# A change to a kernel

A Trainium2 kernel in Tile. Each change is traced through the code before it is run; then its result is given, and at the end why.

## The inputs

From the reference program:

~~~python
D_MODEL = 1024
BATCH = 1
SEQ = 256
DEPTH = 1
ATTN_HEAD_DIM = 64
ATTN_Q_HEADS = 16
ATTN_KV_HEADS = 2
ATTN_GROUP = ATTN_Q_HEADS // ATTN_KV_HEADS
ATTN_WIDTH = ATTN_Q_HEADS * ATTN_HEAD_DIM
ATTN_KV_WIDTH = ATTN_KV_HEADS * ATTN_HEAD_DIM
WINDOW = 128
ATTN_BLOCK = 128
HGRN_EXPAND = 128
HGRN_HEADS = D_MODEL // HGRN_EXPAND
HGRN_K = HGRN_EXPAND
HGRN_V = D_MODEL // HGRN_HEADS
HGRN_KEY_WIDTH = HGRN_HEADS * HGRN_K
HGRN_WIDTH = HGRN_HEADS * HGRN_V
CHUNK = 64
FFN_HIDDEN = -(-(8 * D_MODEL) // (3 * 256)) * 256
EPS = 1e-6
NEG_INF = -1e30
IN_SPLITS = (ATTN_WIDTH, ATTN_KV_WIDTH, ATTN_KV_WIDTH,
             HGRN_KEY_WIDTH, HGRN_KEY_WIDTH, HGRN_WIDTH, HGRN_WIDTH,
             D_MODEL, D_MODEL)
IN_WIDTH = sum(IN_SPLITS)
D_MIX = D_MODEL
SSD_WIDTH = D_MIX // 2
ATTN_WIDTH_2 = D_MIX - SSD_WIDTH
SSD_HEAD_DIM = 64
SSD_HEADS = SSD_WIDTH // SSD_HEAD_DIM
SSD_GROUPS = 2
SSD_HPG = SSD_HEADS // SSD_GROUPS
SSD_STATE = 128
SSD_CONV = 4
SSD_CHUNK = CHUNK
def setup_inputs(seed=0):
    out = dict(first_inputs(seed))
    for name, value in second_inputs(seed + 1).items():
        if name != "x":
            out[name + "_2"] = value
    return out
def setup_inputs(seed=0):
    import zlib
    import numpy as np
    out = dict(_drawn_inputs(seed))
    spreads = {}
    factors = {'b_in': 5.032,
     'attn_sinks': 8.0,
     'hgrn_lb_logits': 8.0,
     'hgrn_norm_g': 3.268,
     'norm_mix_w_2': 2.731,
     'ssd_conv_b_2': 8.0,
     'ssd_norm_w_2': 3.632,
     'norm_ffn_w_2': 3.052,
     'd_skip_2': 21.665}
    for name, (base, spread) in spreads.items():
        noise = np.random.default_rng([zlib.crc32(name.encode()), seed]).standard_normal(out[name].shape)
        drawn = base * np.exp(spread * noise) if base else spread * noise
        out[name] = __import__('jax').numpy.asarray(drawn.astype(out[name].dtype))
    for name, factor in factors.items():
        out[name] = (out[name] * factor).astype(out[name].dtype)
    return out
~~~

## The kernel

This version passes the check below. Parts that the changes do not touch are left out, as marked.

~~~python
from collections import defaultdict
import heapq
import einops
import numpy as np
import concourse.bass as bass
import concourse.tile as tile
from concourse import mybir
F32 = mybir.dt.float32
F32R = mybir.dt.float32r
U8 = mybir.dt.uint8
AF = mybir.ActivationFunctionType
ALU = mybir.AluOpType
P = 128
S = 256
D = 1024
KD = D // P
FF = 2816
NFF = FF // P
EPS = 1e-6
RAW = 1040
NRAW, NW, NT2 = 5, 5, 17
T_AQ, T_AK, T_HQ, T_HF, T_HG, T_GA, T_GB = 0, 8, 10, 18, 34, 42, 50
VEC = [
# ... lines 24 to 28 left out
VOFF = {}
# ... lines 30 to 33 left out
NV = _o
ROW = [("sinks", 16), ("dt_bias", 8), ("a_log", 8), ("b_v", 1152), ("c", 1024)]
NR0 = 32
ROFF = {}
_o = 0
# ... lines 39 to 41 left out
NR = _o
NCST = 128 + 128 + 384 + 128
OPT = dict(
# ... lines 45 to 49 left out
LAT = {
# ... lines 51 to 53 left out
TABLE = {AF.Exp: 6, AF.Ln: 6, AF.Sigmoid: 2, AF.Silu: 18}
SET6 = "natural_log_exp_and_others"
PARTS = [list(range(6)), [6, 7]]
class VTile:
    def __init__(self, name, shape, dtype, pool, tag, bufs):
        self.name, self.shape, self.dtype, self.pool, self.tag, self.bufs = name, shape, dtype, pool, tag, bufs
        self.psum = pool == "psum"
        self.real = None
        self.writes, self.reads = [], []
        self.left = 0
        self.live = False
        self.seq = 0
class Ref:
    __slots__ = ("t", "chain", "p0", "p1", "ids")
    def __init__(self, t, chain, p0, p1, ids):
        self.t, self.chain, self.p0, self.p1, self.ids = t, chain, p0, p1, ids
    def __getitem__(self, idx):
        if not isinstance(idx, tuple):
            idx = (idx,)
        a, b = idx[0].start or 0, idx[0].stop
        b = self.p1 - self.p0 if b is None else b
        return Ref(self.t, self.chain + (("i", idx),), self.p0 + a, self.p0 + b, self.ids[(slice(None),) + idx[1:]])
    def rearrange(self, pat, **kw):
        return Ref(self.t, self.chain + (("r", pat, kw),), self.p0, self.p1, einops.rearrange(self.ids, pat, **kw))
    def to_broadcast(self, shape):
        return Ref(self.t, self.chain + (("b", shape),), self.p0, self.p1, self.ids)
    def bitcast(self, dt):
        return Ref(self.t, self.chain + (("c", dt),), self.p0, self.p1, self.ids)
    @property
    def n(self):
        return self.ids.size
    def region(self):
        if self.t.psum:
            return (0, P, 0, 1 << 30)
        return (self.p0, self.p1, int(self.ids.min()), int(self.ids.max()) + 1)
    def real(self):
        x = self.t.real
        for c in self.chain:
            if c[0] == "i":
                x = x[c[1]]
            elif c[0] == "r":
                x = x.rearrange(c[1], **c[2])
            elif c[0] == "b":
                x = x.to_broadcast(c[1])
            else:
                x = x.bitcast(c[1])
        return x
def _real(x):
    return x.real() if isinstance(x, Ref) else x
def _hit(a, b):
    return a[0] < b[1] and b[0] < a[1] and a[2] < b[3] and b[2] < a[3]
class Op:
    __slots__ = ("i", "eng", "dur", "fn", "deps", "succ", "tiles", "key", "table", "ndep", "ready", "start", "end", "nbytes", "cnt", "alts")
class Program:
    def __init__(self, tc):
        self.tc, self.nc = tc, tc.nc
        self.ops = []
        self.T = 0.0
        self.keyfn = None
        self.tags = {}
        self.seqs = defaultdict(int)
    def tile(self, shape, dtype, tag, name, bufs=1, pool="sb"):
        t = VTile(name, list(shape), dtype, pool, tag, bufs)
        assert self.tags.setdefault((pool, tag), bufs) == bufs, (tag, bufs)
        t.seq = self.seqs[pool, tag]
        self.seqs[pool, tag] += 1
        ids = np.arange(int(np.prod(shape[1:])), dtype=np.int32).reshape([1] + list(shape[1:]))
        return Ref(t, (), 0, shape[0], ids)
    def op(self, eng, dur, fn, reads, writes, table=None, key=None, nbytes=0):
        o = Op()
        o.i, o.eng, o.dur, o.fn, o.table, o.nbytes = len(self.ops), eng, dur, fn, table, nbytes
        o.cnt = 1
        o.alts = {eng: (dur, fn, table)}
        deps = set()
        tiles = {}
# ... lines 129 to 135 left out
        for r in writes:
# ... lines 137 to 141 left out
            for j, w in r.t.reads:
                if _hit(g, w):
                    deps.add(j)
            cov = lambda w: g[0] <= w[0] and w[1] <= g[1] and g[2] <= w[2] and w[3] <= g[3]
            r.t.writes = [(j, w) for j, w in r.t.writes if not cov(w)]
            r.t.reads = [(j, w) for j, w in r.t.reads if not cov(w)]
# ... lines 148 to 155 left out
        o.key = key
        if eng == "PE":
            self.T += dur / 1e3
        self.ops.append(o)
        return o
    def act(self, out, in_, func, bias=None, scale=None, accum_out=None, key=None):
        nap = sum(isinstance(x, Ref) for x in (bias, scale))
        dur = out.n * 0.8333 + (51 if in_.t.psum else 93) + 93 * nap + (93 if accum_out is not None else 0)
        reads = [in_] + [x for x in (bias, scale) if isinstance(x, Ref)]
        writes = [out] + ([accum_out] if accum_out is not None else [])
        def fn():
            kw = {}
            if bias is not None:
                kw["bias"] = _real(bias)
            if scale is not None:
                kw["scale"] = _real(scale)
            if accum_out is not None:
                kw["accum_out"] = accum_out.real()
            self.nc.scalar.activation(out.real(), in_.real(), func, **kw)
        return self.op("ACT", dur, fn, reads, writes, TABLE.get(func), key)
    def either(self, out, in_, scale=None, bias=None, func=AF.Copy, key=None):
        o = self.act(out, in_, func, bias=bias, scale=scale, key=key)
        nap = sum(isinstance(x, Ref) for x in (bias, scale))
        dur = out.n * (1.0417 if in_.t.psum else 0.5208) + 68 + 61 * nap
        def f():
            v = self.nc.vector
            if scale is None and bias is None:
                v.tensor_copy(out.real(), in_.real())
            elif bias is None:
                v.tensor_scalar(out=out.real(), in0=in_.real(), scalar1=_real(scale), scalar2=None, op0=ALU.mult)
            elif scale is None:
                v.tensor_scalar(out=out.real(), in0=in_.real(), scalar1=_real(bias), scalar2=None, op0=ALU.add)
            else:
                v.tensor_scalar(out=out.real(), in0=in_.real(), scalar1=_real(scale), scalar2=_real(bias), op0=ALU.mult, op1=ALU.add)
        o.alts["DVE"] = (dur, f, None)
        return o
    def square(self, out, in_, accum_out=None, key=None):
        o = self.act(out, in_, AF.Square, accum_out=accum_out, key=key)
        def f():
            if accum_out is None:
                self.nc.vector.tensor_tensor(out=out.real(), in0=in_.real(), in1=in_.real(), op=ALU.mult)
            else:
                self.nc.vector.scalar_tensor_tensor(
                    out=out.real(), in0=in_.real(), scalar=1.0, in1=in_.real(), op0=ALU.mult, op1=ALU.mult,
                    accum_out=accum_out.real())
        if not in_.t.psum:
            o.alts["DVE"] = (out.n * 1.0417 + 68, f, None)
        return o
    def tt(self, out, in0, in1, op, key=None):
        f = lambda: self.nc.vector.tensor_tensor(out=out.real(), in0=in0.real(), in1=in1.real(), op=op)
        return self.op("DVE", out.n * 1.0417 + 68, f, [in0, in1], [out], key=key)
    def stt(self, out, in0, scalar, in1, op0, op1, accum_out=None, key=None):
        def f():
            kw = {} if accum_out is None else {"accum_out": accum_out.real()}
            self.nc.vector.scalar_tensor_tensor(
                out=out.real(), in0=in0.real(), scalar=_real(scalar), in1=in1.real(), op0=op0, op1=op1, **kw)
        reads = [in0, in1] + ([scalar] if isinstance(scalar, Ref) else [])
        writes = [out] + ([accum_out] if accum_out is not None else [])
        dur = out.n * 1.0417 + 68 + (61 if isinstance(scalar, Ref) else 0)
        return self.op("DVE", dur, f, reads, writes, key=key)
    def ts(self, out, in0, s1, s2, op0, op1=None, key=None):
        def f():
            kw = {} if op1 is None else {"op1": op1}
            self.nc.vector.tensor_scalar(out=out.real(), in0=in0.real(), scalar1=_real(s1), scalar2=_real(s2), op0=op0, **kw)
        sc = [s for s in (s1, s2) if isinstance(s, Ref)]
        dur = out.n * (1.0417 if in0.t.psum else 0.5208) + 68 + 61 * len(sc)
        return self.op("DVE", dur, f, [in0] + sc, [out], key=key)
    def vec(self, dur, fn, reads, writes, key=None):
        return self.op("DVE", dur, fn, reads, writes, key=key)
    def mm(self, out, lhsT, rhs, start, stop, key=None):
        fast = lhsT.t.dtype == F32R
        dur = rhs.n * (0.4167 if fast else 1.6667) + 1
        f = lambda: self.nc.tensor.matmul(out.real(), lhsT.real(), rhs.real(), start=start, stop=stop)
        return self.op("PE", dur, f, [lhsT, rhs], [out], key=key)
    def group(self, calls, key=None):
        dur = sum(c[2].n * 0.4167 + 1 for c in calls)
        def f():
            for out, a, b, start, stop in calls:
                self.nc.tensor.matmul(out.real(), a.real(), b.real(), start=start, stop=stop)
        o = self.op("PE", dur, f, [x for c in calls for x in (c[1], c[2])], [calls[0][0]], key=key)
        o.cnt = len(calls)
        return o
    def batch(self, calls, key=None):
        dur = sum(c[2].n * 1.6667 + 1 for c in calls)
        def f():
            for out, a, b, start, stop in calls:
                self.nc.tensor.matmul(out.real(), a.real(), b.real(), start=start, stop=stop)
        return self.op("PE", dur, f, [x for c in calls for x in (c[1], c[2])], [c[0] for c in calls], key=key)
    def tr(self, out, in_, ident, key=None):
        f = lambda: self.nc.tensor.transpose(out.real(), in_.real(), ident.real())
        return self.op("PE", 107, f, [in_, ident], [out], key=key)
    def dma(self, out, src, nbytes, key=None, eng="SP"):
        reads = [src] if isinstance(src, Ref) else []
        writes = [out] if isinstance(out, Ref) else []
        f = lambda: {"SP": self.nc.sync, "ACT": self.nc.scalar}[eng].dma_start(out=_real(out), in_=_real(src))
        return self.op(eng, 475, f, reads, writes, key=self.T if key is None else key, nbytes=nbytes)
    def schedule(self):
        ops = self.ops
# ... lines 254 to 262 left out
        for o in ops:
            for t in o.tiles:
                left[id(t)] = t.left
                t.live = False
                t.avail = 0.0
        cand = {e: {} for e in ("PE", "ACT", "DVE", "SP", "POOL")}
        def enter(o):
            for e in o.alts:
                cand[e][o.i] = o
# ... lines 272 to 280 left out
        def gate(o):
            g = 0.0
            need = None
            for t in o.tiles:
                if not t.live:
                    k = (t.pool, t.tag)
                    if t.bufs == 1 and t.seq != nxt[k]:
                        return None
                    need = need or defaultdict(int)
# ... lines 290 to 300 left out
        while n_done < len(ops):
# ... lines 302 to 304 left out
            for e, c in cand.items():
# ... lines 306 to 308 left out
                for o in c.values():
# ... lines 310 to 314 left out
                    tb = o.alts[e][2]
                    if tb is not None and tb != table and o.key > cur + ahead:
                        held = True
                        continue
                    r = max(o.ready[e], g, fe)
                    s = o.key
                    if tb is not None and tb != table:
                        s += tp
                    if e != o.eng:
                        z = cur > OPT["split"]
                        if free[o.eng] <= r + (altw if z else OPT["altw1"]) or o.key + (altp if z else OPT["altp1"]) > cur:
                            continue
                    lst.append((s, o.i, r, o))
                    if dmin is None or r < dmin:
                        dmin = r
                if dmin is not None and (best is None or dmin < best[0]):
                    best = (dmin, e, lst)
            if best is None:
                if held and ahead < 1e8:
                    ahead = 1e9
                    continue
# ... lines 336 to 340 left out
            pick = a
            if e != "SP":
                later = [x for x in lst if dmin + 1e-6 < x[2] <= dmin + la and x[2] < dmin + a[3].alts[e][0]]
                if later:
                    b = min(later)
                    if b[0] < a[0] - (b[2] - dmin) / 1e3 * law:
                        pick = b
            _, _, st, o = pick
            o.eng = e
            o.dur, o.fn, o.table = o.alts[e]
            if o.table is not None and o.table != table:
                st = max(st, free[e] + 1283)
                table = o.table
# ... lines 354 to 367 left out
            for x in o.alts:
                del cand[x][o.i]
            if o.cnt > 1 and e == "PE":
                cur = max(cur, o.key)
            order.append(o)
# ... lines 373 to 378 left out
            for j in o.succ:
                x = ops[j]
                x.ndep -= 1
                for xe in x.ready:
                    lat = 0 if e == "SP" else LAT.get((e, xe), 130)
                    x.ready[xe] = max(x.ready[xe], o.end + lat)
                if x.ndep == 0:
                    enter(x)
        self.time = max(o.end for o in ops)
        order.sort(key=lambda o: (o.start, o.i))
        return order
    def emit(self, order, pools):
        nc = self.nc
        table = None
        with self.tc.manual_schedule():
            for o in order:
                for t in o.tiles:
                    if t.real is None:
                        t.real = pools[t.pool].tile(t.shape, t.dtype, tag=t.tag, name=t.name, bufs=t.bufs)
                if o.eng == "ACT" and o.table is not None and o.table != table:
                    table = o.table
                    if table == 6:
                        nc.scalar.preload_act_table_set(SET6)
                o.fn()
def record(pr, d):
    act, either, square, tt, stt, ts, mm, tr, dma, vec = pr.act, pr.either, pr.square, pr.tt, pr.stt, pr.ts, pr.mm, pr.tr, pr.dma, pr.vec
    nc = pr.nc
    ALL = slice(None)
    def big(tag, name, dtype=F32, shape=None):
        return pr.tile(shape or [P, KD, S], dtype, tag, name)
    def t2(shape, name):
        return pr.tile(shape, F32, "t2", name, NT2)
    def bank(shape=None):
        return pr.tile(shape or [P, 512], F32, "ps", "ps", 8, "psum")
    def bank2():
        return bank([P, 2, S])
    def pair(tag, name):
        return big(tag + "h", name + "h", F32R), big(tag + "l", name + "l", F32R)
    def pair_sh(tag, name, m0):
        x = big(tag + "h", name + "h", F32R, [P, KD, S + 2]), big(tag + "l", name + "l", F32R, [P, KD, S + 2])
        sh = mod[:, m0:m0 + 8].rearrange("p (k o) -> p k o", o=1).to_broadcast([P, KD, 2])
        act(x[0][:, :, S:S + 2], sh, AF.Copy)
        tt(x[1][:, :, S:S + 2], sh, x[0][:, :, S:S + 2].bitcast(F32), ALU.subtract)
        return x
    def hl_of(t):
        return lambda k: (t[0][:, k, :], t[1][:, k, :])
    def memset(t, val):
        pr.op("POOL", 300, lambda: nc.gpsimd.memset(t.real(), val), [], [t], key=-1.0)
    cst_t = pr.tile([P, NCST], F32, "cst", "cst_t")
    vec_t = pr.tile([P, NV], F32, "vec", "vec_t")
    row_t = pr.tile([P, NR0], F32, "row", "row_t")
    bv_t = big("ml", "bv_t", shape=[P, 1152])
    crow = pr.tile([P, D], F32, "crow", "crow")
    mod = pr.tile([P, 48], F32, "mod", "mod")
    fac = pr.tile([P, 2, 8], F32, "fac", "fac")
    g1e = pr.tile([P, 8], F32, "g1e", "g1e")
    lbt = pr.tile([P, 4, 8], F32, "lbt", "lbt")
    nbf = pr.tile([P, 8], F32, "nbf", "nbf")
    bq = pr.tile([P, 8], F32, "bq", "bq")
    nsink = pr.tile([P, 16], F32, "nsink", "nsink")
    cmask_t = pr.tile([P, 2, P], U8, "cmask", "cmask_t")
    ones = {}
    for nm, v in (("d", 1.0 / D), ("s", 1.0 / 512), ("1", 1.0)):
        ones[nm] = pr.tile([P, P], F32, "ones" + nm, "ones_" + nm)
        memset(ones[nm], v)
    eps = pr.tile([P, 1], F32, "eps", "eps")
    memset(eps, EPS)
    rc0 = pr.tile([P, 1], F32, "rc0", "rc0")
    eps2 = pr.tile([P, 1], F32, "eps2", "eps2")
    memset(eps2, EPS * EPS)
    keep = pr.tile([P, 512], F32, "keep", "keep")
    memset(keep, 1.0)
    memset(keep.rearrange("p (c l) -> p c l", l=64)[:, :, 0:1], 0.0)
    aTs = []
    for i in range(2):
        t = pr.tile([P, 2, 2, P], F32, f"aT{i}", f"aT{i}")
        memset(t, 0.0)
        aTs.append(t)
    ident, utri = cst_t[:, 0:128], cst_t[:, 128:256]
    amask, smask = cst_t[:, 256:640], cst_t[:, 640:768]
    lb, omlb = lbt[:, 0], lbt[:, 1]
    def V(name, i=0, n=1):
        o, w = VOFF[name]
        return vec_t[:, o + i:o + i + n]
    def R(name):
        o, w = ROFF[name]
        return row_t[:, o:o + w]
    def wload(src, n):
        T = pr.T
        raw = pr.tile([P, RAW], F32, "raw", "raw", NRAW)
        dma(raw[:, :n], src, n * 512, key=T - 30)
        wh = pr.tile([P, RAW], F32R, "wh", "wh", NW)
        wl = pr.tile([P, RAW], F32R, "wl", "wl", NW)
        either(wh[:, :n], raw[:, :n], key=T - OPT["lead"])
        tt(wl[:, :n], raw[:, :n], wh[:, :n].bitcast(F32), ALU.subtract, key=T - OPT["lead"])
        return wh, wl
    def mm3(ps, w, i, hl, k, first, last):
        hi, lo = hl(k)
        a, b = w[0][:, i * P:(i + 1) * P], w[1][:, i * P:(i + 1) * P]
        pr.group([(ps, a, hi, first, False), (ps, a, lo, False, False), (ps, b, hi, False, last)])
    def gemm(ps, src, hl, nk=KD):
        for k0 in range(0, nk, 8):
            n = min(8, nk - k0)
            w = wload(src[:, k0:k0 + n, :], n * P)
            for i in range(n):
                mm3(ps, w, i, hl, k0 + i, k0 + i == 0, k0 + i == nk - 1)
    def gemm_multi(ws, pss, hl, parts):
        order = [k for p in parts for k in p]
        for part in parts:
            for j in range(len(pss)):
                for k in part:
                    mm3(pss[j], ws[j], k, hl, k, k == order[0], k == order[-1])
    def split(hi, lo, src):
        either(hi, src)
        tt(lo, src, hi.bitcast(F32), ALU.subtract)
    def rsq(out, x, bias=None):
        act(out, x, AF.Ln, bias=(eps if bias is None else bias)[:, 0:1])
        act(out, out, AF.Exp, scale=-0.5)
    class Stats:
        def __init__(self, n, w=None, tail=True):
            self.n, self.w, self.f, self.tail = n, w, 0, tail
            self.acc = [pr.tile([P, S], F32, f"acc{i}", f"acc{i}") for i in range(1 if w is None else 2)]
        def add(self, src):
            f = self.f
            self.f += 1
            if f == self.n - 1 and self.tail:
                self.last = pr.tile([P, S], F32, "sql", "sql")
                square(self.last, src)
                return
            if f == 0:
                square(self.acc[0], src)
                if self.w is not None:
                    ts(self.acc[1], self.acc[0], self.w(f), None, ALU.mult)
                return
            sq = pr.tile([P, S], F32, "sq", "sq", 2)
            square(sq, src)
            tt(self.acc[0], self.acc[0], sq, ALU.add)
            if self.w is not None:
                stt(self.acc[1], sq, self.w(f), self.acc[1], ALU.mult, ALU.add)
        def parts(self, which=0):
            return [self.acc[which]] + ([self.last] if self.tail else [])
        def rows(self, ones, which=0, bias=None):
            ps = bank()
            parts = self.parts(which)
            for i, a in enumerate(parts):
                mm(ps[:, :S], ones, a, i == 0, i == len(parts) - 1)
            r = pr.tile([P, S], F32, f"r{which}", "r")
            rsq(r, ps[:, :S], bias)
            return r
        def cols(self, ones):
            ps = bank()
            parts = self.parts()
            for t in range(2):
                for i, a in enumerate(parts):
                    mm(ps[:, 2 * t:2 * t + 2], a[:, t * P:(t + 1) * P], ones[:, 0:2], i == 0, i == len(parts) - 1)
            r = pr.tile([P, 4], F32, "rc", "rc")
            rsq(r, ps[:, 0:4])
            return r
    def scaled(u, src, g, f):
        either(u[0][:, f, :S], src[:, f, :], g(f))
        stt(u[1][:, f, :S], src[:, f, :], g(f), u[0][:, f, :S].bitcast(F32), ALU.mult, ALU.subtract)
    def normed(u, src, g, r, sh=None, n=KD):
        for f in range(n):
            t = pr.tile([P, S], F32, "un", "un", 3)
            stt(t, src[:, f, :], g(f), r, ALU.mult, ALU.mult)
            if sh is None:
                split(u[0][:, f, :], u[1][:, f, :], t)
            else:
                either(u[0][:, f, :], t, bias=sh(f), func=AF.Identity)
                stt(u[1][:, f, :], t, sh(f), u[0][:, f, :].bitcast(F32), ALU.add, ALU.subtract)
    n_ada = [0]
    def ada(n, off=0.0):
        for _ in range(n):
            i = n_ada[0]
            if i >= 48:
                return
            n_ada[0] += 1
            raw = pr.tile([P, RAW], F32, "raw", "raw", NRAW)
            dma(raw[:, :D], d["wada"][i], D * 512, key=pr.T - 30)
            stt(raw[:, :D], raw[:, :D], 1.0, crow, ALU.mult, ALU.mult, accum_out=mod[:, i:i + 1], key=pr.T + off)
    class Chain:
        def __init__(self, name):
            self.base = pr.T + OPT["o_" + name]
            self.sp = OPT["s_" + name]
            self.i = 0
        def __enter__(self):
            pr.keyfn = self.key
            return self
        def __exit__(self, *a):
            pr.keyfn = None
        def key(self, o):
            self.i += 1
            return self.base + self.sp * self.i
    def attn_pair(q, krows, vcols, bias, init, sink, yh, yl):
        xs = [t2([P, 384], "ax") for _ in range(2)]
        st = pr.tile([P, 2, 8], F32, "ast", "ast", 3)
        pss = [bank() for _ in range(2)]
        rows = [slice(64 * e, 64 * e + 64) for e in range(2)]
        pr.batch([(pss[e][:, lo:lo + n], q[rows[e], 128 - lo // 2:256 - lo // 2], krows(e)[rows[e], 0:n], True, True)
                  for lo, n in ((0, 256), (256, 128)) for e in range(2)])
        for e in range(2):
            x, ps, b = xs[e], pss[e], bias(e)
            for i, (lo, hi) in enumerate(((0, 256), (256, 384))):
                def f(x=x, ps=ps, lo=lo, hi=hi, b=b, i=i, e=e):
                    nc.vector.tensor_tensor_reduce(
                        out=x[:, lo:hi].real(), in0=ps[:, lo:hi].real(), in1=b[i].real(), op0=ALU.add, op1=ALU.min,
                        scale=-1.0, scalar=_real(init(e)), accum_out=st[:, e, i:i + 1].real())
                rd = [ps[:, lo:hi], b[i]] + ([init(e)] if isinstance(init(e), Ref) else [])
                vec((hi - lo) * 1.0417 + 137, f, rd, [x[:, lo:hi], st[:, e, i:i + 1]]).cnt = 2
            for i, (lo, hi) in enumerate(((0, 256), (256, 384))):
                act(x[:, lo:hi], x[:, lo:hi], AF.Exp, bias=st[:, e, i:i + 1], scale=-1.0, accum_out=st[:, e, 2 + i:3 + i])
        if sink is not None:
            tt(st[:, :, 4:6], st[:, :, 0:2], sink.to_broadcast([P, 2, 2]), ALU.add)
            act(st[:, :, 4:6], st[:, :, 4:6], AF.Exp)
            tt(st[:, :, 2:4], st[:, :, 2:4], st[:, :, 4:6], ALU.add)
        vec(94, lambda: nc.vector.reciprocal(out=st[:, :, 6:8].real(), in_=st[:, :, 2:4].real()), [st[:, :, 2:4]], [st[:, :, 6:8]])
        pts = []
        for e in range(2):
            x = xs[e]
            either(x[:, 0:256], x[:, 0:256], st[:, e, 6:7])
            either(x[:, 256:384], x[:, 256:384], st[:, e, 7:8])
            ps = bank()
            tr(ps[:, 0:128], x[:, 256:384], ident)
            tr(ps[:, 128:256], x[:, 0:128], ident)
            tr(ps[:, 256:384], x[:, 128:256], ident)
            pt = t2([P, 384], "apt")
            either(pt, ps[:, 0:384])
            pts.append(pt)
        y = bank()
        pr.batch([(y[rows[e], 0:256], vcols(e, 0), pts[e][:, 0:256], True, False) for e in range(2)]
                 + [(y[rows[e], 128:256], vcols(e, 1), pts[e][:, 256:384], False, True) for e in range(2)])
        either(yh, y[:, :S])
        tt(yl, y[:, :S], yh.bitcast(F32), ALU.subtract)
    h = big("h", "h")
    dma(h[:, 0:1, :], d["xT"][:, 0:1, :], 256 * 512, key=-101, eng="ACT")
    dma(vec_t[:, 0:8], d["vec"][:, 0:8], 8 * 512, key=-100, eng="ACT")
    warm = bank()
    for _ in range(8):
        mm(warm[:, 0:128], ones["1"], ones["1"], True, True, key=-100)
    xg = pair("yh", "xg1")
    vtok = pr.tile([P, 2, 1152], F32, "vtok", "vtok")
    st1 = Stats(KD, tail=False)
    gmix = lambda f: V("norm_mix_g", f)
    w3 = []
    for c in range(4):
        for a in ((2 * c, 2 * c + 1), (2 * c + 1, 2 * c + 2)):
            if a[0] > 0:
                dma(h[:, a[0]:a[1], :], d["xT"][:, a[0]:a[1], :], (a[1] - a[0]) * 256 * 512, key=-90 + a[0] / 2)
        if c == 3:
            dma(vec_t[:, 8:], d["vec"][:, 8:], (NV - 8) * 512, key=-90 + c + 0.6)
        for f in (2 * c, 2 * c + 1):
            if f == 0:
                ts(xg[0][:, 0, :S], h[:, 0, :], gmix(0), None, ALU.mult, key=-99)
                stt(xg[1][:, 0, :S], h[:, 0, :], gmix(0), xg[0][:, 0, :S].bitcast(F32), ALU.mult, ALU.subtract, key=-90)
            else:
                scaled(xg, h, gmix, f)
    for f in range(KD):
        st1.add(h[:, f, :])
    def v_part(n, first):
        pv = [[bank() for _ in range(2)] for _ in range(n)]
        per = 2 // n
        for c in range(KD // per):
            T = pr.T
            raw = pr.tile([P, RAW], F32, "raw", "raw", NRAW)
            wh = pr.tile([P, RAW], F32R, "wh", "wh", NW)
            wl = pr.tile([P, RAW], F32R, "wl", "wl", NW)
            begin = first and c == 0
            for i, cs in enumerate((slice(0, 384), slice(384, 768)) if begin else (slice(0, 768),)):
                m = cs.stop - cs.start
                dma(raw[:, cs], d["wv"][c if first else KD + c, :, cs], m * 512,
                    key=-90 + c / 2 - 0.25 - begin * (1 - i / 10) if first else T - 30)
                if begin:
                    act(wh[:, cs], raw[:, cs], AF.Copy, key=-99 + i)
                else:
                    either(wh[:, cs], raw[:, cs], key=T - OPT["lead"])
                tt(wl[:, cs], raw[:, cs], wh[:, cs].bitcast(F32), ALU.subtract, key=(-98 + i) if begin else T - OPT["lead"])
            for k2 in range(per):
                k = per * c + k2
                for t in range(n):
                    cols = slice((k2 + t) * 384, (k2 + t + 1) * 384)
                    a, b = wh[:, cols], wl[:, cols]
                    if begin:
                        tok = [slice(0, P), slice(P, S)]
                        for x, w in ((0, a), (0, b), (1, a)):
                            for i in range(2):
                                pr.group([(pv[t][i][:, :384], xg[x][:, 0, tok[i]], w, x == 0 and w is a, False)])
                        continue
                    for i in range(2):
                        hi, lo = xg[0][:, k, i * P:(i + 1) * P], xg[1][:, k, i * P:(i + 1) * P]
                        o = pv[t][i][:, :384]
                        pr.group([(o, hi, a, k == 0, False), (o, hi, b, False, False), (o, lo, a, False, k == 7)])
        return pv
    def v_evac(t3, pv):
        for i in range(2):
            sl = slice(t3 * 384, (t3 + 1) * 384)
            stt(vtok[:, i, sl], pv[i][:, :384], rc[:, 2 * i:2 * i + 1], bv_t[:, sl], ALU.mult, ALU.add)
    pv = v_part(2, True)
    rc = st1.cols(ones["d"])
    r = st1.rows(ones["d"])
    dma(bv_t, d["rows"][0:1, NR0:NR0 + 1152].to_broadcast([P, 1152]), 1152 * 512, key=-8)
    ts(nbf, V("b_in", T_HF, 8), -1.0, None, ALU.mult)
    ts(bq, V("b_in", T_AQ, 8), 0.125, None, ALU.mult)
    for t in range(2):
        v_evac(t, pv[t])
    u = pair("u", "u1")
    pv = v_part(1, False)
    with Chain("n1"):
        normed(u, h, gmix, r)
    v_evac(2, pv[0])
    hl = hl_of(u)
    A_all = big("yhh", "A_all", shape=[P, 4, 2, S])
    K_all = big("yhl", "K_all", shape=[P, 4, 2, S])
    Q_all = big("ml", "Q_all", shape=[P, 4, 2, S])
    on = big("mh", "on")
    wi = d["wi"]
    dma(cst_t, d["cst"], NCST * 512, key=-5)
    dma(row_t, d["rows"][0:1, 0:NR0].to_broadcast([P, NR0]), NR0 * 512, key=-4)
    for i in range(2):
        vec(135, lambda i=i: nc.vector.tensor_copy(cmask_t[:, i, :].real(), utri.real()), [utri], [cmask_t[:, i, :]])
    tt(lbt[:, 3], V("lb1", 0, 8), V("lb0", 0, 8), ALU.subtract)
    ts(nsink, R("sinks"), -1.0, None, ALU.mult)
    def hgrn_units(p, hl, r=None):
        fb, qb = bank2(), bank2()
        for j in range(2):
            gemm(fb[:, j, :], wi[T_HF + 2 * p + j], hl)
        for j in range(2):
            gemm(qb[:, j, :], wi[T_HQ + 2 * p + j], hl)
        if p == 0:
            act(lb, lbt[:, 3], AF.Sigmoid, scale=-1.0)
            act(omlb, lbt[:, 3], AF.Sigmoid)
        if r is not None:
            fr, qr = t2([P, 2, S], "fr"), t2([P, 2, S], "qr")
            for x, ps in ((fr, fb), (qr, qb)):
                for j in range(2):
                    tt(x[:, j, :], ps[:, j, :], r, ALU.mult)
            fb, qb = fr, qr
        return p, fb, qb
    def hgrn_gates(p, fb, qb):
        for j in range(2):
            f = 2 * p + j
            act(A_all[:, p, j, :], fb[:, j, :], AF.Sigmoid, bias=V("b_in", T_HF + f))
            act(K_all[:, p, j, :], fb[:, j, :], AF.Sigmoid, bias=nbf[:, f:f + 1], scale=-1.0)
        for j in range(2):
            f = 2 * p + j
            act(Q_all[:, p, j, :], qb[:, j, :], AF.Sigmoid, bias=V("b_in", T_HQ + f))
            stt(Q_all[:, p, j, :], qb[:, j, :], V("b_in", T_HQ + f), Q_all[:, p, j, :], ALU.add, ALU.mult)
    def hgrn_pair(p):
        ch = "p h (c l) -> p (h c) l"
        A, K, Q = A_all[:, p], K_all[:, p], Q_all[:, p]
        flat = "p h s -> p (h s)"
        for j in range(2):
            f = 2 * p + j
            act(A[:, j, :], A[:, j, :], AF.Ln, bias=lb[:, f:f + 1], scale=omlb[:, f:f + 1])
        B = A
        Bf = B.rearrange(flat)
        vec(2 * (512 * 1.0417 + 34), lambda: nc.vector.tensor_tensor_scan(
            out=Bf.real(), data0=keep.real(), data1=Bf.real(), initial=0.0, op0=ALU.mult, op1=ALU.add),
            [keep, Bf], [Bf])
        Dm, E2, D4 = t2([P, 2, S], "hD"), t2([P, 2, S], "hE2"), t2([P, 2, S], "hD4")
        Bc, Dc = B.rearrange(ch, l=64), Dm.rearrange(ch, l=64)
        tt(Dc, Bc, Bc[:, :, 31:32].to_broadcast([P, 8, 64]), ALU.subtract)
        c3 = lambda x: x.rearrange("p h (c l) -> p h c l", l=64)[:, :, 0:3]
        tt(c3(D4), c3(B)[:, :, :, 63:64].to_broadcast([P, 2, 3, 64]), c3(B), ALU.subtract)
        act(E2, Dm, AF.Exp, scale=-1.0)
        act(Dm, Dm, AF.Exp)
        act(c3(D4), c3(D4), AF.Exp)
        act(B, B, AF.Exp)
        tt(Dm, Dm, Q, ALU.mult)
        for j in range(2):
            f = 2 * p + j
            stt(E2[:, j, :], K[:, j, :], omlb[:, f:f + 1], E2[:, j, :], ALU.mult, ALU.mult)
        for j in range(2):
            f = 2 * p + j
            stt(D4[:, j, 0:192], K[:, j, 0:192], omlb[:, f:f + 1], D4[:, j, 0:192], ALU.mult, ALU.mult)
        tt(Q, B, Q, ALU.mult)
        aT = aTs[p % 2]
        ps = bank([P, 2, 2, P])
        ji = [(j, i, i * P) for j in range(2) for i in range(2)]
        pr.batch([(ps[:, j, i, :], E2[:, j, o:o + P], Dm[:, j, o:o + P], True, True) for j, i, o in ji])
        pr.batch([(ps[0:64, j, i, 64:128], D4[:, j, o:o + 64], Q[:, j, o + 64:o + P], True, True) for j, i, o in ji])
        for j in range(2):
            vec(335, lambda j=j, ps=ps: nc.vector.copy_predicated(aT[:, j].real(), cmask_t.real(), ps[:, j].real()),
                [cmask_t, ps[:, j], aT[:, j]], [aT[:, j]])
        for j in range(2):
            either(D4[:, j, 0:64], D4[:, j, 0:64], B[:, j, 127:128])
            either(Q[:, j, 192:256], Q[:, j, 192:256], B[:, j, 191:192])
        KT, ST = t2([P, 2, P], "hKT"), t2([P, 2, P], "hST")
        ps = bank([P, 4, P])
        for j in range(2):
            tr(ps[:, j, :], D4[:, j, 0:128], ident)
        either(KT, ps[:, 0:2])
        def vh(j, i):
            f = 2 * p + j
            return vtok[:, i, 128 + f * P:128 + (f + 1) * P]
        ps = bank([P, 4, P])
        for j in range(2):
            mm(ps[:, j, :], KT[:, j, :], vh(j, 0), True, True)
        either(ST, ps[:, 0:2])
        o = bank([P, 2, 2, P])
        for j in range(2):
            mm(o[:, j, 0, :], aT[:, j, 0, :], vh(j, 0), True, True)
            mm(o[:, j, 1, :], aT[:, j, 1, :], vh(j, 1), True, False)
            mm(o[:, j, 1, :], Q[:, j, 128:256], ST[:, j], False, True)
        ot, hs = t2([P, 2, 2, P], "hO"), pr.tile([P, 8], F32, "hs", "hs", 2)
        for j in range(2):
            for i in range(2):
                square(ot[:, j, i, :], o[:, j, i, :], hs[:, 2 * j + i:2 * j + i + 1])
        act(hs[:, 4:8], hs[:, 0:4], AF.Ln, bias=eps[:, 0:1], scale=1.0 / 128)
        act(hs[:, 4:8], hs[:, 4:8], AF.Exp, scale=-0.5)
        for j in range(2):
            for i in range(2):
                either(ot[:, j, i, :], o[:, j, i, :], hs[:, 4 + 2 * j + i:5 + 2 * j + i])
        ps = bank([P, 2, 2, P])
        for j in range(2):
            for i in range(2):
                tr(ps[:, j, i, :], ot[:, j, i, :], ident)
        for j in range(2):
            f = 2 * p + j
            either(on[:, f, :], ps[:, j].rearrange("p i t -> p (i t)"), V("hgrn_norm_g", f))
    yA = pair("ya", "ya")
    def keys():
        kb = bank2()
        gemm(kb[:, 0, :], wi[T_AK], hl)
        either(kraw, kb[:, 0, :], bias=V("b_in", T_AK), func=AF.Identity)
        for g in range(2):
            for e in range(2):
                dma(kd[64 * e:64 * e + 64, g, :], kraw[64 * g:64 * g + 64, :], 64 * 1024, key=pr.T - 30)
    kraw = t2([P, S], "kraw")
    kd = t2([P, 2, S], "kd")
    def attn1_unit(j):
        qb = bank2()
        gemm(qb[:, 0, :], wi[T_AQ + j], hl)
        q = t2([P, S], "aq")
        either(q, qb[:, 0, :], 0.125, bq[:, j:j + 1], AF.Identity)
        g = j // 4
        so = ROFF["sinks"][0] + 2 * j
        with Chain("a1"):
            attn_pair(
                q, lambda e: kd[:, g, :], lambda e, i: vtok[:, i, 64 * g:64 * g + 64],
                lambda e: (amask[:, 0:256], amask[:, 256:384]),
                lambda e: nsink[:, 2 * j + e:2 * j + e + 1],
                row_t[:, so:so + 2].rearrange("p (a b) -> p a b", b=1),
                yA[0][:, j, :], yA[1][:, j, :],
            )
    for p in range(4):
        hgrn_gates(*(hgrn_units(p, hl_of(xg), r) if p == 0 else hgrn_units(p, hl)))
        with Chain("h"):
            hgrn_pair(p)
        if p == 0:
            keys()
        attn1_unit(2 * p)
        attn1_unit(2 * p + 1)
    hgs = []
    for p in range(4):
        sg = t2([P, 2, S], "hg")
        b = bank2()
        for j in range(2):
            gemm(b[:, j, :], wi[T_HG + 2 * p + j], hl)
        for j in range(2):
            act(sg[:, j, :], b[:, j, :], AF.Sigmoid, bias=V("b_in", T_HG + 2 * p + j))
        hgs.append(sg)
    dma(crow, d["rows"][0:1, NR - 1024:NR].to_broadcast([P, D]), D * 512, key=pr.T - 40)
    act(crow, crow, AF.Silu)
    hA = hl_of(yA)
    ma = Q_all.rearrange("p a b s -> p (a b) s")
    for f in range(8):
        b = bank2()
        gemm(b[:, 0, :], wi[T_GA + f], hl)
        ada(1, OPT["ada"])
        gemm(b[:, 1, :], d["wba"][f], hA)
        sg = pr.tile([P, S], F32, "un", "sga", 3)
        act(sg, b[:, 0, :], AF.Sigmoid, bias=V("b_in", T_GA + f))
        tt(ma[:, f, :], b[:, 1, :], sg, ALU.mult)
    yH = pair("yh", "yh")
    for p in range(4):
        f2 = slice(2 * p, 2 * p + 2)
        sg = hgs[p]
        tt(sg, sg, on[:, f2, :], ALU.mult)
        split(yH[0][:, f2, :], yH[1][:, f2, :], sg)
    mg = pair("ya", "mg")
    hH, hM = hl_of(yH), hl_of(mg)
    for f in range(8):
        b = bank2()
        gemm(b[:, 0, :], wi[T_GB + f], hl)
        ada(1, OPT["ada"])
        gemm(b[:, 1, :], d["wbh"][f], hH)
        m = pr.tile([P, S], F32, "un", "sgb", 3)
        act(m, b[:, 0, :], AF.Sigmoid, bias=V("b_in", T_GB + f))
        tt(m, b[:, 1, :], m, ALU.mult)
        tt(m, m, ma[:, f, :], ALU.add)
        split(mg[0][:, f, :], mg[1][:, f, :], m)
    xg = pair("yh", "xg2")
    st2 = Stats(KD, tail=False)
    gffn = lambda f: V("norm_ffn_g", f)
    for f in range(KD):
        b = bank2()
        gemm(b[:, 0, :], d["wo"][f], hM)
        tt(h[:, f, :], b[:, 0, :], h[:, f, :], ALU.add)
        scaled(xg, h, gffn, f)
        st2.add(h[:, f, :])
    def ztiles(name, tags):
        zh = [big(t + "h", f"{name}h{i}", F32R) for i, t in enumerate(tags)]
        zl = [big(t + "l", f"{name}l{i}", F32R) for i, t in enumerate(tags)]
        return zh, zl
# ... lines 883 to 886 left out
    with Chain("r"):
        r = st2.rows(ones["d"])
    u = pair("u", "uf1")
    with Chain("n3"):
# ... lines 891 to 940 left out
    NG = 4
    def conv(f, src):
        t = xbc[:, f, :]
        either(t, src, V("cw3", f), V("conv_b", f), AF.Identity)
        for dd in (1, 2, 3):
            stt(t[:, dd:], src[:, :S - dd], V(f"cw{3 - dd}", f), t[:, dd:], ALU.mult, ALU.add)
        act(t, t, AF.Silu)
    def deferred(src, xg, stats, which, bias):
# ... lines 949 to 951 left out
        with Chain("r"):
            r = stats.rows(ones["d"], which, bias)
        outs = []
        for p in pss:
            c = pr.tile([P, 2], F32, "shc", "shc", 4)
            x = t2([P, S], "xin")
            vec(71, lambda c=c, p=p: nc.vector.tensor_copy(c.real(), p[:, S:S + 2].real()), [p[:, S:S + 2]], [c])
            tt(x, p[:, :S], r, ALU.mult)
            either(x, x, bias=c[:, 0:1], func=AF.Identity)
# ... lines 961 to 967 left out
    for f in range(NG):
        conv(f, src[f])
    r1 = st3.rows(ones["d"])
    x1 = pr.tile([P, KD, S], F32, "vtok", "x1")
    for f in range(NG, 8):
# ... lines 973 to 980 left out
    def gates():
        for p in range(2):
            b = bank2()
            for j in range(2):
                gemm(b[:, j, :], w2[2 * p + j], hl)
            act(sz[:, 2 * p:2 * p + 2, :], b, AF.Silu)
    tz = big("yhh", "tz")
    dma(tz, d["toep"], 2048 * 512)
    vec(541, lambda: nc.vector.memset(tz[0:64, :, 192:256].real(), -1e30), [], [tz[0:64, :, 192:256]])
    v2 = [t2([P, 512], "v2") for _ in range(2)]
    dts = pr.tile([P, 7, 16], F32, "dts", "dts")
# ... lines 992 to 1008 left out
    h8 = lambda a: a.rearrange("p (h d) -> p h d", d=64)
    b8 = lambda a: a.rearrange("p (h d) -> p h d", d=1).to_broadcast([P, 8, 64])
    def ssd():
        av = pr.tile([P, 8], F32, "av", "av")
# ... lines 1013 to 1016 left out
        ts(t3, tb, 2.0, None, ALU.add)
        vec(170, lambda: nc.vector.reciprocal(out=t3.real(), in_=t3.real()), [t3], [t3])
        tt(tb, tb, t3, ALU.mult)
        tt(t3, tb, tb, ALU.mult)
# ... lines 1021 to 1025 left out
        stt(dt, t1, 0.0, t4, ALU.max, ALU.add)
        tt(two(adt), two(dt), av.rearrange("p (i h) -> p i h", i=1).to_broadcast([P, 2, 8]), ALU.mult)
        ps = bank()
        mm(ps[:, 0:16], utri, adt, True, True)
        mm(ps[:, 16:24], ones["1"], adt[:, 0:8], True, True)
        vec(81, lambda ps=ps: nc.vector.tensor_copy(acs.real(), ps[:, 0:16].real()), [ps[:, 0:16]], [acs])
        tt(t1[:, 0:8], ps[:, 16:24], acs[:, 0:8], ALU.subtract)
        ps = bank()
        mm(ps[0:16, 0:128], adt, utri, True, True)
        arow = pr.tile([16, P], F32, "arow", "arow")
        either(arow, ps[0:16, 0:128])
        adr = pr.tile([1, 16, P], F32, "adr", "adr", 1, "dram")
        dma(adr.rearrange("o h t -> (o h) t"), arow, 16 * 512)
        abc = [t2([P, 4, P], "abc") for _ in range(4)]
        for n in range(4):
            dma(abc[n], adr[:, 4 * n:4 * n + 4].to_broadcast([P, 4, P]), 512 * 512)
        act(t1[:, 0:8], t1[:, 0:8], AF.Exp)
        X = [t2([P, 512], "X") for _ in range(2)]
# ... lines 1044 to 1062 left out
        for i in range(2):
# ... lines 1064 to 1066 left out
            cb = pr.tile([P, 2, P], F32, "un", "cb", 3)
            either(cb, cbp[:, 0:2, :])
            for g in range(2):
                rb = abc[2 * i + g]
                m = m_all[:, i, g]
                if i == 1:
                    ce = ce_all[:, g]
                    act(ce, rb, AF.Exp)
                    tt(ce, ce, CT[:, g:g + 1, P:S].to_broadcast([P, 4, P]), ALU.mult)
                for e in range(4):
                    hh = 8 * i + 4 * g + e
                    stt(m[:, e, :], rb[:, e, :], acs[:, hh:hh + 1], smask, ALU.subtract, ALU.add)
                act(m, m, AF.Exp)
                tt(m, m, cb[:, g:g + 1, :].to_broadcast([P, 4, P]), ALU.mult)
        for f in range(4):
            y = bank()
# ... lines 1083 to 1094 left out
    def ssd_out():
        st = Stats(4)
        for p in range(2):
            f2 = slice(2 * p, 2 * p + 2)
            tt(ys[:, f2, :], ys[:, f2, :], sz[:, f2, :], ALU.mult)
            st.add(ys[:, 2 * p, :])
            st.add(ys[:, 2 * p + 1, :])
        r = st.rows(ones["s"])
        for f in range(4):
            t = pr.tile([P, S], F32, "un", "un", 3)
            stt(t, ys[:, f, :], V("ssd_norm_w", f), r, ALU.mult, ALU.mult)
            split(y2[0][:, f, :], y2[1][:, f, :], t)
# ... lines 1107 to 1176 left out
    with Chain("f"):
        r = st5.rows(ones["d"])
    r1s = r.rearrange("p (f s) -> p f s", f=1)
    for f0, f1 in ((0, 1), (1, 2), (2, 4), (4, 6), (6, 8)):
        tt(ot[:, f0:f1, :], x1[:, f0:f1, :], r1s.to_broadcast([P, f1 - f0, S]), ALU.mult)
        dma(d["out"][:, f0:f1, :], ot[:, f0:f1, :], (f1 - f0) * 256 * 512, key=1e9)
def tile_two_blocks(tc, *args):
    d = dict(zip(_INS + ["out"], args))
    pr = Program(tc)
    record(pr, d)
    order = pr.schedule()
    with tc.tile_pool(name="sb", bufs=1) as sb, tc.tile_pool(name="psum", bufs=8, space=bass.MemoryType.PSUM) as ps, \
            tc.tile_pool(name="dram", bufs=1, space=bass.MemoryType.DRAM) as dr:
        pr.emit(order, {"sb": sb, "psum": ps, "dram": dr})
def _pack(w):
    k, f = w.shape
    return w.reshape(k // P, P, f // P, P).transpose(2, 1, 0, 3)
def _cols(v):
    return v.reshape(-1, P).T
def _consts():
    i = np.arange(P)
    up = i[:, None] <= i[None, :]
    neg = np.float32(-1e30)
    z = np.float32(0.0)
    am = np.concatenate([
        np.where(i[None, :] > i[:, None], z, neg),
        np.where(i[None, :] <= i[:, None], z, neg),
        np.where(i[None, :] <= i[:, None], z, neg),
    ], axis=1)
    return np.concatenate([np.eye(P), up, am, np.where(up, z, neg)], axis=1).astype(np.float32)
def _layout(inp):
    a = {k: np.asarray(v) for k, v in inp.items()}
    x = a["x"][0]
    vec = {
        "norm_mix_g": a["norm_mix_g"][0], "b_in": a["b_in"][0], "lb0": a["hgrn_lb_logits"][0],
        "lb1": a["hgrn_lb_logits"][1], "hgrn_norm_g": a["hgrn_norm_g"][0], "norm_ffn_g": a["norm_ffn_g"][0],
# ... lines 1213 to 1217 left out
    for i in range(4):
        vec[f"cw{i}"] = a["ssd_conv_w_2"][0, i]
    for i in range(3):
        vec[f"fw{i}"] = a["ffn_conv_w_2"][0, i]
    row = {
        "b_v": np.concatenate([a["b_in"][0, 1152:1280], a["b_in"][0, 3328:4352]]), "sinks": a["attn_sinks"][0],
# ... lines 1224 to 1234 left out
    return {
        "xT": x.T.reshape(KD, P, S).transpose(1, 0, 2),
        "vec": np.concatenate([_cols(vec[n]) for n, _ in VEC], axis=1),
        "rows": np.concatenate([row[n] for n, _ in ROW])[None],
        "cst": _consts(),
        "wi": _pack(w_in),
# ... lines 1241 to 1251 left out
_INS = ["xT", "vec", "rows", "cst", "wi", "wv", "wba", "wbh", "wo", "wg", "wu", "wd", "wada", "w2", "w2v",
        "toep", "wo2", "wup", "wd2"]
def kernel(**inputs):
# ... lines 1255 to 1262 left out
    for name in _INS:
        a = _np.ascontiguousarray(laid[name])
        arrays[f"in_{name}_dram"] = a
        args.append(nc.dram_tensor(f"in_{name}_dram", a.shape, _mybir.dt.from_np(a.dtype), kind="ExternalInput").ap())
    args.append(nc.dram_tensor("out_0_dram", (P, KD, S), _mybir.dt.float32, kind="ExternalOutput").ap())
# ... lines 1268 to 1273 left out
~~~

## The check

Each version is built for the chip and then run in the instruction-level simulator with its race detector on. The run must end, and the outputs must be finite and agree with the reference within bounds. A version can fail by a data race, a semaphore race, a deadlock, NaN or inf, wrong values, a read of memory that it has not written, or a refusal by the build. The simulator fills memory that was never written with NaN and refuses most reads of bytes that still belong to an earlier tile. Tile gives a tile its slot at its first write; tiles of one tag take their slots in the order in which the code first writes them, while other ready work may be reordered; a deadlock over slots is found when the kernel is built.

## Change 1, to the kernel above

~~~diff
--- before.py
+++ after.py
@@ -610,8 +610,7 @@
         either(yh, y[:, :S])
         tt(yl, y[:, :S], yh.bitcast(F32), ALU.subtract)
     h = big("h", "h")
-    dma(h[:, 0:1, :], d["xT"][:, 0:1, :], 256 * 512, key=-101, eng="ACT")
-    dma(vec_t[:, 0:8], d["vec"][:, 0:8], 8 * 512, key=-100, eng="ACT")
+    dma(h[:, 0:1, :], d["xT"][:, 0:1, :], 256 * 512, key=-101)
     warm = bank()
     for _ in range(8):
         mm(warm[:, 0:128], ones["1"], ones["1"], True, True, key=-100)
@@ -646,7 +645,9 @@
             for i, cs in enumerate((slice(0, 384), slice(384, 768)) if begin else (slice(0, 768),)):
                 m = cs.stop - cs.start
                 dma(raw[:, cs], d["wv"][c if first else KD + c, :, cs], m * 512,
-                    key=-90 + c / 2 - 0.25 - begin * (1 - i / 10) if first else T - 30)
+                    key=-100 + i if begin else -90 + c / 2 + 0.25 if first else T - 30, eng="ACT" if begin and i == 0 else "SP")
+                if begin and i == 0:
+                    dma(vec_t[:, 0:8], d["vec"][:, 0:8], 8 * 512, key=-99.5, eng="ACT")
                 if begin:
                     act(wh[:, cs], raw[:, cs], AF.Copy, key=-99 + i)
                 else:
@@ -675,7 +676,7 @@
     pv = v_part(2, True)
     rc = st1.cols(ones["d"])
     r = st1.rows(ones["d"])
-    dma(bv_t, d["rows"][0:1, NR0:NR0 + 1152].to_broadcast([P, 1152]), 1152 * 512, key=-8)
+    dma(bv_t, d["rows"][0:1, NR0:NR0 + 1152].to_broadcast([P, 1152]), 1152 * 512, key=-6)
     ts(nbf, V("b_in", T_HF, 8), -1.0, None, ALU.mult)
     ts(bq, V("b_in", T_AQ, 8), 0.125, None, ALU.mult)
     for t in range(2):
~~~

### Trace

1. The diff, in order.
   - Hunk 1: `dma(h[:, 0:1, :], ...)` moves from ACT to SP at key -101, and the load of `vec_t[:, 0:8]` disappears from this place. Tiles: "h", "vec".
   - Hunk 2: in `v_part`, the `raw` load takes new keys and goes on ACT when `begin and i == 0`. The removed `vec_t[:, 0:8]` load is recorded here instead, on ACT, key -99.5. Tiles: "raw", "vec".
   - Hunk 3: the `bv_t` load changes key from -8 to -6. Tile: "ml".

2. Hunk 1, `h`. Columns of `h[:, 0, :]` are still written by a recorded DMA ahead of every reader: `dma(h[:, 0:1, :], ...)` stands before `warm = bank()` and before the `for c in range(4)` loop. Both SP and ACT are legal in `dma`'s dictionary `{"SP": self.nc.sync, "ACT": self.nc.scalar}`, and both are HWDGE issuers of the same 16 engines by the Trainium skill's DMA page. Later h loads cover `a[0] > 0` only: (1,2), (2,3), (3,4) and so on up to (7,8); the last pair (7,8) and the c=3 slice `(7, 8)` use `h[:, 7:9]` truncated by neither, since a=(6,7) and (7,8) are end-exclusive. Every block 1 to 7 is loaded once. Closed.

3. Hunk 2, the `raw` load. At begin, c=0, i=0 covers columns 0:384 on ACT, and i=1 covers 384:768 on SP with key -99. For c=1 the key is -90+0.5+0.25 = -89.25; for c=7, -86.25; for `first` False it is T-30. Is `raw` written before read? The `act(wh[:, cs], raw[:, cs], ...)` for each piece is recorded after that piece's `dma`, so the read sees the write in the tile's `writes` list. The regions 0:384 and 384:768 are disjoint. Closed by the order of these two lines.

4. Hunk 2, the moved `vec_t` load. Who reads `vec_t[:, 0:8]`, and when are those reads recorded? `gmix = lambda f: V("norm_mix_g", f)` yields `vec_t[:, o + f:o + f + 1]`. The body of VEC is left out, but `_layout` lists "norm_mix_g" first, and the before code loaded 0:8 early and 8: only at key -86.4, so the eight gains sit at columns 0 to 7.

5. The loop `for c in range(4)` runs before `pv = v_part(2, True)`. First trip, c=0, f=0: `ts(xg[0][:, 0, :S], h[:, 0, :], gmix(0), ...)` and the `stt` at key -90 read column 0. f=1: `scaled(xg, h, gmix, 1)` reads column 1. Middle trip, c=2: columns 4 and 5. Last, c=3: columns 6 and 7. All 16 reads are recorded while the only write into `vec_t` is `dma(vec_t[:, 8:], ...)`, recorded in trip c=3, and its region starts at 8, so `_hit` is false against columns 0 to 7.

6. Could the key (-99.5 against -99) still place the load first? `op` forms dependencies in recording order. The read side is partly left out, but it can only use writes already recorded. When the load is recorded later, the printed write loop runs: `for j, w in r.t.reads: if _hit(g, w): deps.add(j)`. Its region 0:8 hits the reads of columns 0 to 7, so the DMA acquires dependencies on those 16 instructions. `if x.ndep == 0: enter(x)` then withholds it from the candidates until all have been scheduled. The key ranks only ready operations and cannot reverse this edge.

7. Does that make a cycle? The reads need `h` blocks, whose loads are on SP and independent of `vec_t`. The DMA follows them, and nothing earlier waits for it. The scheduler ends. `emit` issues in start order under `manual_schedule`, so the reads of column 0 precede the load in the program as well, and Tile sees a write after a read rather than a read after a write.

8. Consequence: the `ts` for f=0 takes its per-partition scalar from `vec_t[:, 0:1]`, bytes no instruction has written; the memory holds NaN at best, or the tile has no slot yet at the read, since the `8:` load starts several SP issues later. `normed` reads the gains after the load correctly, but `xg` is already spoilt.

9. Hunk 3: `bv_t` at key -6 is still recorded before `v_evac`, the first reader through `bv_t[:, sl]`. That recording order closes it.

10. Weighing: the inverted order of steps 5 and 6 holds on every schedule and is met by the first vector instructions on `xg`. A NaN would follow from the same read, later. The forecast is a read of never-written memory; a build refusal of the unslotted read is the lesser alternative.

Verdict before the run: it reads memory that it has not written, or goes out of bounds (chance of passing: 3 in 100).

### Result

The version read memory that it had not written, or went out of bounds.

~~~text
RuntimeError: Attempt to read data for sbuf tensor vec_t_105 (id: 19) accessed memory that's uninitialized
~~~

## Trying a fix

Steps 4 to 8 found this fault. The uninitialized `vec_t_105` is `vec_t`, read through `gmix` at columns 0 to 7 before the load moved into `v_part`. The repair must record that load ahead of the gain reads, keeping ACT and key -99.5 behind the first `raw` piece.

~~~diff
--- before.py
+++ after.py
@@ -612,4 +612,5 @@
     h = big("h", "h")
     dma(h[:, 0:1, :], d["xT"][:, 0:1, :], 256 * 512, key=-101)
+    dma(vec_t[:, 0:8], d["vec"][:, 0:8], 8 * 512, key=-99.5, eng="ACT")
     warm = bank()
     for _ in range(8):
@@ -647,6 +648,4 @@
                 dma(raw[:, cs], d["wv"][c if first else KD + c, :, cs], m * 512,
                     key=-100 + i if begin else -90 + c / 2 + 0.25 if first else T - 30, eng="ACT" if begin and i == 0 else "SP")
-                if begin and i == 0:
-                    dma(vec_t[:, 0:8], d["vec"][:, 0:8], 8 * 512, key=-99.5, eng="ACT")
                 if begin:
                     act(wh[:, cs], raw[:, cs], AF.Copy, key=-99 + i)
~~~

Every read of `vec_t[:, 0:8]` now finds the load among the recorded writes and waits for it. The load depends on nothing, and key -100 still ranks the first `raw` piece before it on ACT. No tile or byte is added. What remains is the new order of SP loads meeting the left-out slot gates of `schedule`; each load is recorded before its readers, so that risk is small. Chance of passing: 94 in 100.

The patched version passed the check.

The run confirms that the check passes with the load recorded before `for c in range(4)`; the patched version was not run on a chip. The patch cures the fault and adds no more order than the gain reads need. ACT and key -99.5 stay; only the recording place in `v_part` is given up. Any place between the definition of `vec_t` and that loop would serve. Neither hunk was run alone, and the forecast's claim on every read rests on left-out lines of `op`.

## Why change 1 failed

The deciding rule comes from the code: dependencies follow recording order, and the key ranks only operations that are already ready. Before the change, the load stood right after the first `h` load and ahead of the loop, so the gain reads depended on it. On a chip (not run) the failing program's order would use whatever those bytes held as gains and spoil `xg`, by the code alone.

The trace in hindsight. The forecast was right, by the right cause. Steps 5 and 6 decided it and hold. Step 2 is false where it says the slices "use `h[:, 7:9]`": the last pair is (7, 8), so the code loads `h[:, 7:8]`; its conclusion that blocks 1 to 7 are each loaded once holds. Recounted: -89.25, -86.25, -99 and -86.4 agree. Step 6 on the read side and step 4 on the columns rested on left-out lines; the message, which names no columns, and the pass of the patched version together support both. The message also settles how step 8's read ended: the build did not refuse it, and the read was of unwritten bytes.

To carry over. When a load in a recorded program moves to a later place in the recording, check that it is still recorded before the first instruction that reads those bytes; a smaller scheduling key cannot undo the dependency formed by recording order.
